# A change to a kernel

A Trainium2 kernel in raw Bass. Each change is traced through the code before it is run; then its result is given, and at the end why.

## The inputs

From the reference program:

~~~python
D_MODEL = 1024
BATCH = 1
SEQ = 512
DEPTH = 1
MEM_LEN = 256
EPS = 1e-6
S5_WIDTH = 512
S5_GROUP = 16
S5_GROUPS = S5_WIDTH // S5_GROUP
S5_STATE = 64
SGU_WIDTH = 1024
SGU_HEADS = 8
SGU_HEAD_DIM = SGU_WIDTH // SGU_HEADS
CHUNK = 128
XATTN_HEADS = 4
XATTN_HEAD_DIM = D_MODEL // XATTN_HEADS
D_FF = ((8 * D_MODEL // 3 + 255) // 256) * 256
OFF_U = S5_WIDTH
OFF_V = OFF_U + SGU_WIDTH
OFF_GA = OFF_V + SGU_WIDTH
OFF_GB = OFF_GA + D_MODEL
IN_COLS = OFF_GB + D_MODEL
DEPTH_2 = 2
HEAD_DIM = 64
BLOCK = 128
ROPE_THETA = 10000.0
FOX_HEADS = 8
DSA_HEADS = 8
IDX_HEADS = 4
IDX_DIM = 64
DSA_TOPK_MAX = 256
RET_HEADS = 8
SWA_Q_HEADS = 8
SWA_KV_HEADS = 2
SWA_WINDOW = 128
N_BRANCH = 4
BRANCH_WIDTH = 8 * HEAD_DIM
D_FF_2 = 2816
CONV_WIDTH = 3
N_IN = sum(COL_SIZES)
_drawn_inputs = setup_inputs
def setup_inputs(seed=0):
    out = dict(first_inputs(seed))
    for name, value in second_inputs(seed + 1).items():
        if name != "x":
            out[name + "_2"] = value
    return out
def setup_inputs(seed=0):
    import zlib
    import numpy as np
    out = dict(_drawn_inputs(seed))
    spreads = {}
    factors = {'s5_lam_re': 64.0,
     'sgu_ln_g': 6.073,
     'sgu_ln_b': 6.312,
     'sgu_bias': 3.577,
     'xattn_norm_g': 8.0,
     'mem_norm_g': 6.455,
     'forget_bias_2': 31.544,
     'ret_norm_2': 5.306,
     'attn_sinks_2': 59.47,
     'conv_b_2': 4.88,
     'final_norm_2': 7.737,
     'ffn_norm_g': 6.608,
     'ffn_norm_2': 3.678}
    for name, (base, spread) in spreads.items():
        noise = np.random.default_rng([zlib.crc32(name.encode()), seed]).standard_normal(out[name].shape)
        drawn = base * np.exp(spread * noise) if base else spread * noise
        out[name] = __import__('jax').numpy.asarray(drawn.astype(out[name].dtype))
    for name, factor in factors.items():
        out[name] = (out[name] * factor).astype(out[name].dtype)
    return out
~~~

## The kernel

This version passes the check below. Parts that the changes do not touch are left out, as marked.

~~~python
from contextlib import ExitStack
import numpy as np
import concourse.bass as bass
from concourse import mybir
ALU = mybir.AluOpType
ACT = mybir.ActivationFunctionType
F32 = mybir.dt.float32
F32R = mybir.dt.float32r
AXX = mybir.AxisListType.X
P = 128
T = 512
NB = T // P
D = 1024
KD = D // P
# ... lines 15 to 46 left out
LAYER = [[("mix1", 8, 4), ("mix2", 8, 4), ("qB", 8, 1), ("qA", 8, 1), ("kA", 8, 1), ("vA", 8, 1),
          ("qC", 8, 1), ("kC", 8, 1), ("vC", 8, 1), ("gC", 8, 1), ("qD", 8, 1)],
         ("loop", 2, [(f"{s}{n}", u, 1) for n in range(4) for s, u in (("gt", 8), ("br", 4))]),
         [("wo0", 8, 1), ("wo1", 8, 1)],
         ("loop", 5, [("upa", 8, 2), ("upb", 8, 2)]), [("upc", 8, 2), ("dn0", 22, 1), ("dn1", 22, 1)]]
def pad_units(parts):
    n = sum((p[1] if p[0] == "loop" else 1) * sum(u for _, u, _ in (p[2] if p[0] == "loop" else p))
            for p in parts)
    return parts + [[(None, -n % SLOTS, 0)]]
PRIMED = 1
class Ring:
    def __init__(self):
        self.slot, self.split, self.before, self.landed, self.units = {}, {}, {}, {}, {}
        self.room, self.split_room = {}, {}
        at = before = 0
# ... lines 62 to 95 left out
JOBS_LAYER = ["vecs", "ss_at", "mix1", "mix2", "ix1", "ix2", "ix3", "qB", "qA", "kA", "lf", "vA",
              "ft", "fb0", "fb1", "tA", "tB", "qC", "kC", "vC", "gC", "tC", "qD", "tD",
              (2, [f"{s}{n}" for n in range(4) for s in ("gt", "br")]), "wo0", "wo1", "ss_ff",
# ... lines 99 to 102 left out
        self.half, self.before = {}, {}
# ... lines 104 to 137 left out
N_CONSTS = sum(n for _, n in CONSTS)
def constants():
# ... lines 140 to 152 left out
    return np.ascontiguousarray(np.concatenate([np.asarray(tables[n], f32) for n in [n for n, _ in CONSTS] + ["iota"]], axis=1))
# ... lines 154 to 156 left out
def two_blocks(nc, I, out):
    ring, jobs = Ring(), Jobs()
    ds = bass.ds
    with ExitStack() as ctx:
# ... lines 161 to 166 left out
        S = Signals()
# ... lines 168 to 179 left out
        C, at = {}, 0
# ... lines 181 to 189 left out
        small = sb("small", 160)
# ... lines 191 to 250 left out
        gate_b, merged_b = [A(8192, 4, T), A(21296, 4, T)], A(13104, KD, T)
# ... lines 252 to 260 left out
        def turned_blocks(blocks):
            return [(j, b, k0, at) for j in range(NB) for b, k0, n, _, at in blocks if k0 <= j * P < k0 + n]
        def nth_head(br, l):
            return l * (4 * H) + ("fox", "dsa", "ret", "swa").index(br) * H
        def nth_soft(br, l):
            return l * (3 * H) + ("fox", "dsa", "swa").index(br) * H
# ... lines 267 to 272 left out
        for name, reps, after in (("aga", 2, "awo0"), ("aupa", 5, "aupc"), ("bgt0", 2, "bwo0"), ("bupa", 5, "bupc")):
# ... lines 274 to 281 left out
        def _(sp):
# ... lines 283 to 307 left out
            def up(first, second, r0, g):
                return lambda u: [(slice(0, 256), first[ds(r0 + u * P, P), ds(g * 256, 256)]),
# ... lines 310 to 319 left out
            with sp.Fori(0, LAYERS) as l:
                r = l * D
                sp.wait_ge(S["vecs_turned"], 1)
                sp.wait_ge(S["merged_b"], PRIMED + l * 6)
# ... lines 324 to 366 left out
        def _(pe):
# ... lines 368 to 409 left out
            pe.sem_inc(S["s5_out"], PRIMED)
# ... lines 411 to 450 left out
            with pe.Fori(0, 2) as c:
# ... lines 452 to 462 left out
                def out_of_states(t):
                    e, d, j = t // 8, t % 8 // 4, t % 4
                    pe.wait_ge(S["s5_back_dve"], c * 16 + t + 1)
                    pe.wait_ge(S["s5_back_pool"], PRIMED + c * 16 + t + 1)
                    if t % 8 == 0:
                        pe.wait_ge(S["s5_y_read"], PRIMED + c * 2)
# ... lines 469 to 481 left out
            pe.wait_ge(S["s5_y_read"], PRIMED + 4)
# ... lines 483 to 566 left out
            with pe.Fori(0, LAYERS) as l:
                o = fill("bvecs", l)
                pe.wait_ge(S["layer_vecs_loaded"], l * (16 * 8) + 16 * 8)
                pe.transpose(o[:, 0:W_ROWS1], vrow[0:W_ROWS1, 0, :], ident[0:W_ROWS1, 0:W_ROWS1])
                pe.transpose(o[:, W_ROWS1:W_ROWS1 + W_ROWS2], vrow[0:W_ROWS2, 1, :], ident[0:W_ROWS2, 0:W_ROWS2])\
                  .then_inc(S["layer_vecs_turned"], 1)
                square_sum("bss_at", l)
                linear("bmix1", stream, l, ready=normed("bss_at", l))
                linear("bmix2", stream, l, tokens=NB, cols=MIX2)
                pe.wait_ge(S["roped"], PRIMED + l * 5 + 1)
                pe.wait_ge(S["kk_copied"], l * 2 + 1)
                for b in range(1, NB):
                    o = fill(f"bix{b}", l)
                    n = (b + 1) * P
                    for h in range(4):
                        r0 = HD * (h % 2)
                        mm = pe.matmul(o[:, h * T:h * T + n], mix1[r0:r0 + HD, h // 2, b * P:b * P + P],
                                       kII[r0:r0 + HD, 0:n], start=True, stop=True)
                    mm.then_inc(S["index_dots"], 1)
                for name in ("bqB", "bqA", "bkA"):
                    linear(name, stream, l)
                o = fill("blf", l)
                read_out(pe, "bmix2", l)
                for b in range(NB):
                    mm = pe.transpose(o[0:H, b * P:b * P + P], mix2[:, b, MF:MF + H], ident)
                mm.then_inc(S["forget_turned"], 1)
                linear("bvA", stream, l, tokens=NB)
                o = fill("bft", l)
                pe.wait_ge(S["forget_sum"], l + 1)
                for b in range(NB):
                    if b == 0:
                        plain(pe)
                    mm = pe.transpose(o[:, b * H:b * H + H], fF[0:H, b * P:b * P + P], ident[0:H, 0:H])
                mm.then_inc(S["forget_turned"], 1)
                for g in range(2):
                    o = fill(f"bfb{g}", l)
                    for h in range(4):
                        mm = pe.matmul(o[:, h * T:h * T + T], onehot[0:H, 4 * g + h, :], fF[0:H, :], start=True, stop=True)
                    mm.then_inc(S["forget_spread"], 1)
                def attend(br, blocks, keys, values, after):
                    for name in after:
                        pe.wait_ge(drained[jobs.half[name[0]]], jobs.nth(name[0], l, name[1]))
                    def scores(i, p):
                        h = i * 2 + p
                        pe.wait_ge(S["heads_staged"], nth_head(br, l) + h + 1)
                        pe.wait_ge(S["heads_scores_read"], PRIMED + nth_head(br, l) + h)
                        for b, k0, n, at, _ in blocks:
                            mm = pe.matmul(ps[0][:, at:at + n], qz[:, p, b * P:b * P + P], keys(i, k0, n),
                                           start=True, stop=True)
                        mm.then_inc(S["heads_scores"], 1)
                    turned = turned_blocks(blocks)
# ... lines 618 to 624 stand in the diff
                        mm.then_inc(S["heads_turned"], 1)
# ... lines 626 to 631 stand in the diff
                                mm = pe.matmul(ps[1][:, 3 * T + b * HD:3 * T + b * HD + HD], probT[:, n * P:n * P + P],
                                               values(j, i, p), start=(n == mine[0][0]), stop=(n == mine[-1][0]))
                        mm.then_inc(S["heads_out"], 1)
                    scores(0, 0)
                    scores(0, 1)
                    with pe.Fori(0, 3) as i:
                        head(i, 0, False)
                        head(i, 1, False)
                    head(3, 0, True)
                    head(3, 1, True)
                    pe.wait_ge(S["heads_out_read"], PRIMED + nth_head(br, l) + H)
                def turn_out(name):
                    o = fill(name, l)
                    for c in range(NB):
                        for b in range(NB):
                            mm = pe.transpose(o[:, c * T + b * P:c * T + b * P + P], otm[:, b, c * P:c * P + P], ident)
                    mm.then_inc(S["y_turned"], 1)
                attend("fox", causal, lambda i, k0, n: K[:, ds(i, 1), k0:k0 + n].rearrange("p a b -> p (a b)"),
                       lambda j, i, p: V[:, j, ds(i * P + p * HD, HD)], (("btA", 0), ("btB", 0)))
                turn_out("btA")
                attend("dsa", causal, lambda i, k0, n: kBB[:, k0:k0 + n],
                       lambda j, i, p: mix2[:, j, MVB:MVB + HD], (("btB", 0), ("bqC", 0)))
                turn_out("btB")
                for name in ("bqC", "bkC"):
                    linear(name, stream, l)
                linear("bvC", stream, l, tokens=NB)
                for name in ("bgC", "btC"):
                    pe.wait_ge(drained[jobs.half[name]], jobs.nth(name, l))
                pe.wait_ge(S["roped"], PRIMED + l * 5 + 4)
                read_out(pe, "bvC", l)
                def ret_scores(i, p):
                    h = i * 2 + p
                    pe.wait_ge(S["heads_staged"], nth_head("ret", l) + h + 1)
                    pe.wait_ge(S["heads_scores_read"], PRIMED + nth_head("ret", l) + h)
                    for j, n, at, _ in forward:
                        mm = pe.matmul(ps[0][:, at:at + n], qz[:, p, j * P:j * P + P],
                                       Q[:, ds(i, 1), j * P:T].rearrange("p a b -> p (a b)"), start=True, stop=True)
                    mm.then_inc(S["heads_scores"], 1)
                def ret_out(i, p):
                    h = i * 2 + p
                    pe.wait_ge(S["heads_scores_read"], PRIMED + nth_head("ret", l) + h + 1)
                    pe.wait_ge(S["heads_out_read"], PRIMED + nth_head("ret", l) + h)
                    for b in range(NB):
                        for j in range(b + 1):
                            at = forward[j][3] + (b - j) * P
                            mm = pe.matmul(ps[1][:, 3 * T + b * HD:3 * T + b * HD + HD], logit[:, p, at:at + P],
                                           V[:, j, ds(i * P + p * HD, HD)], start=(j == 0), stop=(j == b))
                    mm.then_inc(S["heads_out"], 1)
                ret_scores(0, 0)
                with pe.Fori(0, 3) as i:
                    ret_scores(i, 1)
# ... lines 683 to 688 left out
                pe.wait_ge(S["heads_out_read"], PRIMED + nth_head("ret", l) + H)
# ... lines 690 to 694 left out
                attend("swa", window, lambda i, k0, n: kDD[:, ds(i // 2, 1), k0:k0 + n].rearrange("p a b -> p (a b)"),
# ... lines 696 to 722 left out
        def _(act):
# ... lines 724 to 752 left out
            def root(name, l=0, n=T):
                act.wait_ge(S["summed"], nth_norm(name, l))
                evac(rms[:, 0:n], ps[jobs.half[name]][:, 0:n], jobs.half[name], ACT.Sqrt, bias=eps, scale=1.0 / D)
# ... lines 756 to 787 left out
            act.activation(R[13], R[11], ACT.Sin, bias=half_pi[0:32, :], scale=-TWO_PI).then_inc(S["s5_circle"], 1)
# ... lines 789 to 810 left out
            with act.Fori(0, 2) as c:
                act.wait_ge(S["s5_out"], PRIMED + c * 16)
# ... lines 813 to 824 left out
                for t in range(16):
# ... lines 826 to 828 left out
                    if t >= 3:
                        act.wait_ge(S["s5_back_dve"], c * 16 + t - 2)
                        act.wait_ge(S["s5_back_pool"], PRIMED + c * 16 + t - 2)
                    act.activation(trig[:, t % 3, 1, :], turn[:, p, :], ACT.Sin, scale=TWO_PI)
                    act.wait_ge(S["s5_abs"], c * 16 + t + 1)
                    act.activation(trig[:, t % 3, 0, :], whole[:, p, :], ACT.Sin, bias=half_pi, scale=-TWO_PI)\
# ... lines 835 to 838 left out
            act.wait_ge(S["s5_y_read"], PRIMED + 4)
# ... lines 840 to 869 left out
            act.activation(stat[:, 56:60], stat[:, 48:56].rearrange("p (a b) -> p a b", b=2)[:, :, 1], ACT.Sqrt, bias=eps)\
# ... lines 871 to 924 left out
            def x_exp(h):
                act.wait_ge(S["x_max"], h + 1)
                p, half = h % 2, jobs.half[f"axs{h}"]
                for b in range(NB):
                    ins = act.activation(xp[:, p, b, :], ps[half][:, b * M:b * M + M], ACT.Exp, scale=float((D // 4) ** -0.5),
                                         bias=stat[:, 64 + 4 * p + b:65 + 4 * p + b], accum_out=stat[:, 72 + 4 * p + b:73 + 4 * p + b])
# ... lines 931 to 987 left out
            with act.Fori(0, LAYERS) as l:
# ... lines 989 to 997 left out
                def rope_read(name, dst, turn_no):
                    done(act, name, l)
                    act.wait_ge(S["roped"], PRIMED + l * 5 + turn_no)
# ... lines 1001 to 1003 left out
                        ins = act.activation(part[r:r + 32, :, :], banks(h)[r ^ 32:(r ^ 32) + 32, :, :], ACT.Copy)
                    ins.then_inc(drained[h], 1)
                others("bmix1", l)
                ahead("bmix2", l, cols=MIX2)
                rope_read("bmix1", mix1, 0)
                others("bmix2", l, cols=MIX2)
                ahead("bqB", l)
                done(act, "bmix2", l)
                h = jobs.half["bmix2"]
                evac(mix2, banks(h, w=MIX2), h)
                act.wait_ge(S["roped"], PRIMED + l * 5 + 1)
                for r in (0, HD):
                    act.activation(kBB[r:r + HD, :], mix1[0:HD, 2, :], ACT.Copy)
                    ins = act.activation(kII[r:r + HD, :], mix1[HD:P, 2, :], ACT.Copy)
                ins.then_inc(S["kk_copied"], 1)
                for b in range(1, NB):
                    act.wait_ge(S["index_dots"], l * 3 + b)
                    act.wait_ge(S["index_scored"], PRIMED + l * 3 + b - 1)
                    h = jobs.half[f"bix{b}"]
                    evac(relu[:, :, 0:(b + 1) * P], banks(h, w=(b + 1) * P), h, ACT.Relu)
                others("bqB", l)
                ahead("bqA", l)
                rope_read("bqB", qB, 1)
                others("bqA", l)
                ahead("bkA", l)
                done(act, "bqA", l)
                evac(Q, banks(jobs.half["bqA"]), jobs.half["bqA"])
                others("bkA", l)
                ahead("bvA", l)
                done(act, "bkA", l)
                evac(K, banks(jobs.half["bkA"]), jobs.half["bkA"])
                act.wait_ge(S["forget_turned"], l * 2 + 1)
                h = jobs.half["blf"]
                evac(fx[0:H, :], ps[h][0:H, 0:T], h, ACT.Identity, bias=fbias[0:H, :])
                read_out(act, "blf", l)
                steps = Chain(act, S["forget_step"], l * 2)
                steps(act.activation(fe[0:H, :], fx[0:H, :], ACT.Abs))
                steps(act.activation(fe[0:H, :], fe[0:H, :], ACT.Exp, scale=-1.0))
                act.activation(fe[0:H, :], fe[0:H, :], ACT.Ln, bias=ones[0:H, 0:1]).then_inc(S["forget_log"], 1)
                others("bvA", l)
                ahead("bqC", l)
                done(act, "bvA", l)
                evac(V, banks(jobs.half["bvA"]), jobs.half["bvA"])
                act.wait_ge(S["forget_turned"], l * 2 + 2)
                h = jobs.half["bft"]
                evac(ftm[:, :, :], ps[h][:, 0:NB * H].rearrange("p (b h) -> p b h", h=H), h)
                for g in range(2):
                    act.wait_ge(S["forget_spread"], l * 2 + g + 1)
                    h = jobs.half[f"bfb{g}"]
                    evac(fb[:, 4 * g:4 * g + 4, :], banks(h), h)
                def stage(br, src, i, p, scale=HD ** -0.5):
                    act.activation(qz[HD * p:HD * p + HD, p, :], src[HD * p:HD * p + HD, ds(i, 1), :]
                                   .rearrange("p a b -> p (a b)"), ACT.Copy, scale=scale).then_inc(S["heads_staged"], 1)
                def attend(br, blocks, src, sinks=False):
                    def exps(i, p):
                        h = i * 2 + p
                        act.wait_ge(S["heads_scores_read"], PRIMED + nth_head(br, l) + h + 1)
                        if sinks:
                            act.activation(stat[:, 88 + 4 * p:92 + 4 * p], stat[:, 64 + 4 * p:68 + 4 * p], ACT.Exp,
                                           bias=sink[:, ds(h, 1)])
                        for b, _, n, _, at in blocks:
                            ins = act.activation(logit[:, p, at:at + n], logit[:, p, at:at + n], ACT.Exp,
                                                 bias=stat[:, 64 + 4 * p + b:65 + 4 * p + b],
                                                 accum_out=stat[:, 72 + 4 * p + b:73 + 4 * p + b])
                        ins.then_inc(S["heads_probs"], 1)
                    n = len(turned_blocks(blocks)) * P
                    def head(i, p, last):
                        h = i * 2 + p
                        if not last:
                            act.wait_ge(S["heads_scores"], nth_head(br, l) + h + 1)
                            stage(br, src, i + 1, p)
                        act.wait_ge(S["heads_turned"], nth_soft(br, l) + h + 1)
                        act.activation(probT[:, 0:n], ps[1][:, 0:n], ACT.Copy).then_inc(S["heads_turned_read"], 1)
                        if p == 0:
                            exps(i, 1)
                        elif not last:
                            exps(i + 1, 0)
                    stage(br, src, 0, 0)
                    stage(br, src, 0, 1)
                    exps(0, 0)
                    with act.Fori(0, 3) as i:
                        head(i, 0, False)
                        head(i, 1, False)
                    head(3, 0, True)
                    head(3, 1, True)
                def turn_out(name, k, high):
                    act.wait_ge(S["y_turned"], l * 4 + k)
                    act.activation(high, banks(jobs.half[name]), ACT.Copy).then_inc(S["y_high"], 1)
                read_out(act, "bqA", l)
                attend("fox", causal, Q)
                turn_out("btA", 1, yAH)
                act.wait_ge(S["roped"], PRIMED + l * 5 + 2)
                attend("dsa", causal, qB)
                turn_out("btB", 2, yBH)
                others("bqC", l)
                ahead("bkC", l)
                rope_read("bqC", Q, 2)
                others("bkC", l)
                ahead("bvC", l)
                rope_read("bkC", K, 3)
                others("bvC", l)
                ahead("bgC", l)
                done(act, "bvC", l)
                evac(V, banks(jobs.half["bvC"]), jobs.half["bvC"])
                def ret_stage(i, p):
                    h = i * 2 + p
                    stage("ret", K, i, p)
                    act.activation(decay[:, p, :], C["dist"], ACT.Exp, scale=C["logdecay"][:, ds(h, 1)])\
                        .then_inc(S["ret_decay"], 1)
                def ret_head(i, p, last):
                    h = i * 2 + p
                    if not last:
                        act.wait_ge(S["heads_scores"], nth_head("ret", l) + h + 1)
                        act.wait_ge(S["heads_scores_read"], PRIMED + nth_head("ret", l) + h + 1)
                        ret_stage(i + 1, p)
                    act.wait_ge(S["heads_out"], nth_head("ret", l) + h + 1)
                    act.activation(otm[:, :, ds(i * P + p * HD, HD)], ps[1][:, 3 * T:3 * T + NB * HD]
                                   .rearrange("p (b d) -> p b d", d=HD), ACT.Copy).then_inc(S["heads_out_read"], 1)
                act.wait_ge(S["roped"], PRIMED + l * 5 + 4)
                ret_stage(0, 0)
                ret_stage(0, 1)
                with act.Fori(0, 3) as i:
                    ret_head(i, 0, False)
                    ret_head(i, 1, False)
                ret_head(3, 0, True)
                ret_head(3, 1, True)
                act.wait_ge(S["group_centred"], l + 1)
                act.activation(gsq, otm, ACT.Square).then_inc(S["group_squared"], 1)
                act.wait_ge(S["group_var"], l + 1)
                act.activation(stat[:, 0:32], stat[:, 32:64], ACT.Sqrt, bias=eps, scale=1.0 / HD).then_inc(S["group_std"], 1)
                others("bgC", l)
                ahead("bqD", l)
                done(act, "bgC", l)
                evac(gC, banks(jobs.half["bgC"]), jobs.half["bgC"], ACT.Silu)
# ... lines 1138 to 1146 left out
                act.wait_ge(S["roped"], PRIMED + l * 5 + 5)
# ... lines 1148 to 1160 left out
                for c in range(2):
                    act.wait_ge(S["merged_b"], PRIMED + l * 6 + 3 * c + 3)
                    act.activation(merged_bH[c], merged_b[:, 4 * c:4 * c + 4, :], ACT.Copy).then_inc(S["merged_b_high"], 1)
                others("bwo0", l)
                ahead("bwo1", l)
                others("bwo1", l)
                ahead("bupa", l)
                read_out(act, "bwo0", l)
                read_out(act, "bwo1", l)
                square("bss_ff")
                root("bss_ff", l)
                round_norm("bss_ff", l)
                def conv_last(name, g, p, i=0):
                    done(act, name, l, i)
                    act.wait_ge(S["ff_split"], NG + l * NG + g - 1)
                    h = jobs.half[name]
                    for j in range(4):
                        ch = g * 2 + (j if j < 2 else NF + j - 2)
                        ins = act.activation(conv[:, p, j, :], ps[h][:, j * T:j * T + T], ACT.Identity,
                                             scale=vec[:, ds(ch + W_C2, 1)], bias=vec[:, ds(ch + W_CB, 1)])
                    ins.then_inc(S["conv_begun"], 1)
                def silu_b(name, g, p, i=0):
                    read_out(act, name, l, i)
                    act.activation(conv[:, p, 0:2, :], conv[:, p, 0:2, :], ACT.Silu).then_inc(S["silu_b"], 1)
                def round_ff_b(g, p):
                    act.wait_ge(S["ff_ready"], l * NG + g + 1)
                    round_ff(conv[:, p, 0:2, :], g)
                others("bupa", l)
                with act.Fori(0, 5) as i:
                    ahead("bupb", l, i)
                    conv_last("bupa", i * 2, 0, i)
                    others("bupb", l, i)
                    silu_b("bupa", i * 2, 0, i)
                    ahead("bupa", l, i + 1)
                    conv_last("bupb", i * 2 + 1, 1, i)
                    round_ff_b(i * 2, 0)
                    others("bupa", l, i + 1)
                    silu_b("bupb", i * 2 + 1, 1, i)
                    round_ff_b(i * 2 + 1, 1)
                ahead("bdn0", l)
                conv_last("bupc", NG - 1, 0)
                round_units("bdn0", l, 0, range(SPLITS, 7), 512)
                silu_b("bupc", NG - 1, 0)
                round_ff_b(NG - 1, 0)
                round_units("bdn0", l, 0, range(7, NF), 512)
                ahead("bdn1", l)
                others("bdn1", l)
            read_out(act, "bdn0", LAYERS - 1)
            read_out(act, "bdn1", LAYERS - 1)
            square("css_fin")
            root("css_fin")
            for g in range(2):
                act.wait_ge(S["out_turned"], g + 1)
                h = jobs.half[f"cout{g}"]
                evac(o_out[:, :, 512 * g:512 * g + 512], banks(h), h)
        @block.vector
        def _(dve):
            link = Chain(dve, S["dve_step"])
            for name in ("heads_scores_read", "heads_out_read", "s5_y_read", "roped", "index_scored", "merged_b"):
                dve.sem_inc(S[name], PRIMED)
            dve.memset(eps, EPS).then_inc(S["constants_set"], 1)
            dve.memset(half_pi, float(np.pi / 2)).then_inc(S["constants_set"], 1)
            def inverse_root(name, l=0, n=T):
                read_out(dve, name, l)
                dve.reciprocal(rms[:, 0:n], rms[:, 0:n]).then_inc(S["rstd"], 1)
                dve.wait_ge(S["rstd"], nth_norm(name, l))
            def norm(name, buf, gains, n=T):
                inverse_root(name, 0, n)
                for k in range(KD):
                    ins = dve.scalar_tensor_tensor(out=buf[:, k, :], in0=buf[:, k, :], scalar=gains[:, k:k + 1],
                                                   in1=rms[:, 0:n], op0=ALU.mult, op1=ALU.mult)
                ins.then_inc(S["normed"], 1)
            def split_norm(name, gains, l=0):
                inverse_root(name, l)
                first = split_chunks(name, l)
                def whole_chunk(k):
                    dve.scalar_tensor_tensor(out=sq[:, k, :], in0=hT[:, k, :], scalar=gains[:, k:k + 1], in1=rms[:, :],
                                             op0=ALU.mult, op1=ALU.mult).then_inc(S["normed_chunk"], 1)
                whole_chunk(0)
                whole_chunk(1)
                for k in range(KD):
                    dve.wait_ge(S["normed_high"], first + k + 1)
                    dve.tensor_tensor(nL[:, k, :], sq[:, k, :], plainly(nH[:, k, :]), ALU.subtract).then_inc(S["normed_split"], 1)
                    if k + 2 < KD:
                        whole_chunk(k + 2)
            def rest(part, whole_value, high):
                return dve.tensor_tensor(part, whole_value, plainly(high), ALU.subtract)
            def add_back(name, g, l=0):
                done(dve, name, l)
                h = jobs.half[name]
                dve.tensor_tensor(hT[:, 4 * g:4 * g + 4, :], hT[:, 4 * g:4 * g + 4, :], banks(h), ALU.add)\
                   .then_inc(drained[h], 1)
            def wide(v, n):
                return v.unsqueeze(2).to_broadcast([v.shape[0], v.shape[1], n])
            read_out(dve, "avecs")
            norm("ass_mem", mT, vec0[:, V_MEM:V_MEM + KD], n=M)
            split_norm("ass_mix", vec0[:, V_MIX:V_MIX + KD])
            R = [row[0:32, n, :] for n in range(24)]
            lre, lim, lr, theta, k, r, sin, cos, nr, li, den, t1, t2 = (R[n] for n in (4, 5, 10, 8, 9, 1, 12, 13, 14, 15, 16, 17, 18))
            step = row[0:32, 7, 0:2].unsqueeze(2).to_broadcast([32, 2, STATE])
            def halves(v):
                return v.rearrange("p (g s) -> p g s", s=STATE)
            dve.wait_ge(S["s5_loaded"], 48)
            dve.wait_ge(S["s5_step"], 1)
            dve.tensor_tensor(halves(lr), halves(lre), step, ALU.mult).then_inc(S["s5_exponent"], 1)
            link(dve.tensor_tensor(halves(theta), halves(lim), step, ALU.mult))
            link(dve.tensor_scalar(k, theta, INV_2PI, ROUND, ALU.mult, ALU.add))
            link(dve.tensor_scalar(k, k, ROUND, None, ALU.subtract))
            link(dve.scalar_tensor_tensor(out=t1, in0=k, scalar=-C1, in1=theta, op0=ALU.mult, op1=ALU.add))
            link(dve.scalar_tensor_tensor(out=t2, in0=k, scalar=-C2, in1=t1, op0=ALU.mult, op1=ALU.add))
            dve.tensor_scalar(r, t2, INV_2PI, None, ALU.mult).then_inc(S["s5_phase"], 1)
            link(dve.tensor_tensor(t1, lre, lre, ALU.mult))
            link(dve.tensor_tensor(t2, lim, lim, ALU.mult))
# ... lines 1274 to 1301 left out
            with dve.Fori(0, 2) as c:
# ... lines 1303 to 1308 left out
                def rotate(t):
                    dve.wait_ge(S["s5_driven"], c * 16 + t + 1)
                    dve.wait_ge(S["s5_trig"], c * 16 + t + 1)
                    dve.wait_ge(S["s5_out"], PRIMED + c * 16 + (t - 2 if t >= 3 else 0))
# ... lines 1313 to 1316 left out
                def scan(t):
                    p, d = t % 2, t % 8 // 4
                    dve.wait_ge(S["s5_z"], c * 16 + t + 1)
                    dve.wait_ge(S["s5_back_pool"], PRIMED + c * 16 + (t - 1 if t >= 2 else 0))
# ... lines 1321 to 1331 left out
                def output(e):
                    dve.wait_ge(S["s5_out"], PRIMED + c * 16 + 8 * e + 8)
                    u = uT[:, ds(c * 2 + e, 1), :].rearrange("p a b -> p (a b)")
                    dve.scalar_tensor_tensor(out=u, in0=u, scalar=vec0[:, ds(c * 2 + (e + V_D), 1)], in1=ps[1][:, e * T:e * T + T],
                                             op0=ALU.mult, op1=ALU.add).then_inc(S["s5_y_read"], 1)
# ... lines 1337 to 1457 left out
            dve.wait_ge(S["normed"], WHOLE_NORMS["ass_fin"])
            with dve.Fori(0, LAYERS) as l:
                read_out(dve, "bvecs", l)
                split_norm("bss_at", vec[:, W_AT:W_AT + KD], l)
                def rope(name, buf, n):
                    read_out(dve, name, l)
                    turned = Chain(dve, S["rope_step"], l * 10 + n * 2)
                    cos, sin = (C[x].unsqueeze(1).to_broadcast([P, NB, T]) for x in ("cos", "sin"))
                    turned(dve.tensor_tensor(buf, buf, cos, ALU.mult))
                    turned(dve.tensor_tensor(part, part, sin, ALU.mult))
                    dve.tensor_tensor(buf, buf, part, ALU.add).then_inc(S["roped"], 1)
                    dve.wait_ge(S["roped"], PRIMED + l * 5 + n + 1)
                rope("bmix1", mix1, 0)
                read_out(dve, "bmix2", l)
                wi = stat[:, 96:112].rearrange("p (b h) -> p b h", h=4)
                dve.tensor_scalar(wi, mix2[:, :, MW:MW + 4], float(4 ** -0.5 * 64 ** -0.5), None, ALU.mult)\
                   .then_inc(S["index_weights"], 1)
                dve.wait_ge(S["index_weights"], l + 1)
                steps = Chain(dve, S["index_step"], l * 12)
                for b in range(1, NB):
                    n = (b + 1) * P
                    read_out(dve, f"bix{b}", l)
                    steps(dve.tensor_scalar(score[b], relu[:, 0, 0:n], wi[:, b, 0:1], None, ALU.mult))
                    for h in range(1, 4):
                        steps(dve.scalar_tensor_tensor(out=score[b], in0=relu[:, h, 0:n], scalar=wi[:, b, h:h + 1],
                                                       in1=score[b], op0=ALU.mult, op1=ALU.add))
                    dve.tensor_tensor(score[b], score[b], C["cmask"][:, T - n:T], ALU.add).then_inc(S["index_scored"], 1)
                assert steps.n == 12
                dve.wait_ge(S["index_scored"], PRIMED + l * 3 + 3)
                plain(dve)
                with dve.Fori(0, TOPK // 8) as r:
                    taken = Chain(dve, S["topk_step"], l * (6 * TOPK // 8) + r * 6)
                    best = [None] + [stat[:, 112 + 8 * (b - 1):120 + 8 * (b - 1)] for b in range(1, NB)]
                    for b in range(1, NB):
                        plain(dve)
                        taken(dve.max(best[b], score[b]))
                    for b in range(1, NB):
                        plain(dve)
                        taken(dve.match_replace(score[b], best[b], score[b], GONE))
                dve.tensor_copy(selb[:, 0:P], C["cmask"][:, T - P:T])
                for b in range(1, NB):
                    at = causal[b][4]
                    ins = dve.tensor_scalar(selb[:, at:at + (b + 1) * P], score[b], GONE, NEG, ALU.not_equal, ALU.mult)
                ins.then_inc(S["selected"], 1)
                dve.wait_ge(S["selected"], l + 1)
                rope("bqB", qB, 1)
                dve.wait_ge(S["forget_log"], l + 1)
                dve.tensor_copy(onehot[0:H, :, :], ident[0:H, 0:H].unsqueeze(2).to_broadcast([H, H, P]))
                steps = Chain(dve, S["forget_sum_step"], l * 2)
                steps(dve.tensor_scalar(fx[0:H, :], fx[0:H, :], 0.0, None, ALU.min))
                steps(dve.tensor_tensor(fx[0:H, :], fx[0:H, :], fe[0:H, :], ALU.subtract))
# ... lines 1509 to 1529 stand in the diff
                                                           ALU.add, ALU.max, mx[:, b:b + 1])
                        ins.then_inc(S["heads_max"], 1)
                        dve.wait_ge(S["heads_max"], nth_soft(br, l) + h + 1)
                        if sinks:
                            dve.tensor_scalar(mx, mx, sink[:, ds(h, 1)], None, ALU.max).then_inc(S["sink_max"], 1)
                            dve.wait_ge(S["sink_max"], l * H + h + 1)
                        dve.tensor_scalar(mx, mx, -1.0, None, ALU.mult).then_inc(S["heads_scores_read"], 1)
                    def head(i, p, last):
                        h = i * 2 + p
                        if not last:
                            scores(i + 1, p)
                        dve.wait_ge(S["heads_out"], nth_head(br, l) + h + 1)
                        total = stat[:, 72 + 4 * p:76 + 4 * p]
                        if sinks:
                            dve.tensor_tensor(total, total, stat[:, 88 + 4 * p:92 + 4 * p], ALU.add).then_inc(S["sink_sum"], 1)
                            dve.wait_ge(S["sink_sum"], l * H + h + 1)
                        dve.reciprocal(stat[:, 80 + 4 * p:84 + 4 * p], total).then_inc(S["heads_inverse"], 1)
                        dve.wait_ge(S["heads_inverse"], nth_soft(br, l) + h + 1)
# ... lines 1548 to 1555 stand in the diff
                    head(3, 0, True)
                    head(3, 1, True)
                def y_rest(name, k, part, high):
                    dve.wait_ge(S["y_high"], l * 4 + k)
                    h = jobs.half[name]
                    rest(part, banks(h), high).then_inc(drained[h], 1)
                read_out(dve, "bft", l)
                read_out(dve, "bfb0", l)
                read_out(dve, "bfb1", l)
                attend("fox", causal, lambda b, k0, n, to, h: C["cmask"][:, T - n:T])
                y_rest("btA", 1, yAL, yAH)
                attend("dsa", causal, lambda b, k0, n, to, h: selb[:, to:to + n])
                y_rest("btB", 2, yBL, yBH)
                rope("bqC", Q, 2)
                rope("bkC", K, 3)
                def ret_decayed(i, p):
                    h = i * 2 + p
                    dve.wait_ge(S["ret_decay"], l * H + h + 1)
                    dve.wait_ge(S["heads_scores"], nth_head("ret", l) + h + 1)
                    for j, n, at, to in forward:
                        ins = dve.tensor_tensor(logit[:, p, to:to + n], ps[0][:, at:at + n], decay[:, p, 0:n], ALU.mult)
                    ins.then_inc(S["heads_scores_read"], 1)
                plain(dve)
                with dve.Fori(0, 4) as i:
                    ret_decayed(i, 0)
                    ret_decayed(i, 1)
                dve.wait_ge(S["heads_out_read"], PRIMED + nth_head("ret", l) + H)
                grouped = otm.rearrange("p b (h d) -> p (b h) d", d=HD)
                mean, var = stat[:, 0:32], stat[:, 32:64]
                steps = Chain(dve, S["group_step"], l * 3)
                steps(dve.tensor_reduce(mean, grouped, AXX, ALU.add))
                steps(dve.tensor_scalar(mean, mean, 1.0 / HD, None, ALU.mult))
                dve.tensor_tensor(grouped, grouped, wide(mean, HD), ALU.subtract).then_inc(S["group_centred"], 1)
                dve.wait_ge(S["group_squared"], l + 1)
                dve.tensor_reduce(var, gsq.rearrange("p b (h d) -> p (b h) d", d=HD), AXX, ALU.add).then_inc(S["group_var"], 1)
                dve.wait_ge(S["group_std"], l + 1)
                steps(dve.reciprocal(mean, mean))
                dve.tensor_tensor(grouped, grouped, wide(mean, HD), ALU.mult).then_inc(S["group_normed"], 1)
                read_out(dve, "bgC", l)
                dve.wait_ge(S["y_turned"], l * 4 + 3)
                h = jobs.half["btC"]
                for c in range(NB):
                    ins = dve.scalar_tensor_tensor(out=gC[:, c, :], in0=ps[h][:, c * T:c * T + T], scalar=vec[:, W_RET + c:W_RET + c + 1],
                                                   in1=gC[:, c, :], op0=ALU.mult, op1=ALU.mult)
                ins.then_inc(drained[h], 1)
                read_out(dve, "btC", l)
                dve.wait_ge(S["y_high"], l * 4 + 3)
                rest(yCL, gC, yCH).then_inc(S["yc_split"], 1)
                rope("bqD", qD, 4)
                attend("swa", window, lambda b, k0, n, to, h: C["band"][:, 2 * P - n:2 * P], sinks=True)
                y_rest("btD", 4, yDL, yDH)
                with dve.Fori(0, 2) as c:
                    for n in range(4):
# ... lines 1609 to 1611 left out
                        sums = merged_b[:, ds(c * 4, 4), :]
# ... lines 1613 to 1615 left out
                        if n:
                            dve.tensor_tensor(sums, sums, gate, ALU.add).then_inc(S["merged_b"], 1)
                            dve.wait_ge(S["merged_b"], PRIMED + l * 6 + c * 3 + n)
                        dve.sem_inc(drained[h], 1)
                for c in range(2):
                    dve.wait_ge(S["merged_b_high"], l * 2 + c + 1)
                    rest(merged_bL[:, 4 * c:4 * c + 4, :], merged_b[:, 4 * c:4 * c + 4, :], merged_bH[c]).then_inc(S["merged_b_split"], 1)
# ... lines 1623 to 1649 left out
        def _(pool):
# ... lines 1651 to 1656 left out
            pool.sem_inc(S["s5_back_pool"], PRIMED)
# ... lines 1658 to 1691 left out
            pool.wait_ge(S["s5_y_read"], PRIMED + 4)
# ... lines 1693 to 1753 left out
~~~

## The check

Each version is built for the chip and then run in the instruction-level simulator with its race detector on. The run must end, and the outputs must be finite and agree with the reference within bounds. A version can fail by a data race, a semaphore race, a deadlock, NaN or inf, wrong values, a read of memory that it has not written, or a refusal by the build. The simulator fills memory that was never written with NaN and refuses most reads of bytes that still belong to an earlier tile.

## Change 1, to the kernel above

~~~diff
--- before.py
+++ after.py
@@ -618,7 +618,6 @@
                     def head(i, p, last):
                         h = i * 2 + p
                         pe.wait_ge(S["heads_probs"], nth_soft(br, l) + h + 1)
-                        pe.wait_ge(S["heads_out_read"], PRIMED + nth_head(br, l) + h)
                         for n, (j, b, k0, at) in enumerate(turned):
                             mm = pe.transpose(ps[1][:, n * P:n * P + P],
                                               logit[:, p, at + j * P - k0:at + j * P - k0 + P], ident)
@@ -626,6 +625,7 @@
                         if not last:
                             scores(i + 1, p)
                         pe.wait_ge(S["heads_turned_read"], nth_soft(br, l) + h + 1)
+                        pe.wait_ge(S["heads_out_read"], PRIMED + nth_head(br, l) + h)
                         for b in range(NB):
                             mine = [(n, j) for n, (j, bb, _, _) in enumerate(turned) if bb == b]
                             for n, j in mine:
@@ -1509,21 +1509,21 @@
                 dve.tensor_tensor_scan(fF[0:H, :], ones[0:H, 0:1].to_broadcast([H, T]), fx[0:H, :], 0.0, ALU.mult, ALU.add)\
                    .then_inc(S["forget_sum"], 1)
                 def attend(br, blocks, bias, sinks=False):
-                    def scores(i, p):
+                    def scores(i, p, first=False):
                         h = i * 2 + p
                         mx = stat[:, 64 + 4 * p:68 + 4 * p]
-                        dve.wait_ge(S["heads_scores"], nth_head(br, l) + h + 1)
-                        biases = {}
-                        for b, k0, n, at, to in blocks:
-                            biases[b] = bias(b, k0, n, to, h)
-                            if br == "fox":
+                        biases = {b: bias(b, k0, n, to, h) for b, k0, n, _, to in blocks}
+                        if br == "fox":
+                            if not first:
+                                dve.wait_ge(S["heads_turned"], nth_soft(br, l) + h - 1)
+                            for b, k0, n, at, to in blocks:
                                 ins = dve.scalar_tensor_tensor(out=logit[:, p, to:to + n], in0=biases[b], scalar=ftm[:, b, ds(h, 1)],
                                                                in1=fb[:, ds(h, 1), k0:k0 + n].rearrange("p a b -> p (a b)"),
                                                                op0=ALU.add, op1=ALU.subtract)
                                 biases[b] = logit[:, p, to:to + n]
-                        if br == "fox":
                             ins.then_inc(S["fox_biased"], 1)
                             dve.wait_ge(S["fox_biased"], l * H + h + 1)
+                        dve.wait_ge(S["heads_scores"], nth_head(br, l) + h + 1)
                         plain(dve)
                         for b, k0, n, at, to in blocks:
                             ins = dve.tensor_tensor_reduce(logit[:, p, to:to + n], ps[0][:, at:at + n], biases[b], 1.0, -3e38,
@@ -1548,8 +1548,8 @@
                         dve.tensor_tensor(otm[:, :, ds(i * P + p * HD, HD)],
                                           ps[1][:, 3 * T:3 * T + NB * HD].rearrange("p (b d) -> p b d", d=HD),
                                           wide(stat[:, 80 + 4 * p:84 + 4 * p], HD), ALU.mult).then_inc(S["heads_out_read"], 1)
-                    scores(0, 0)
-                    scores(0, 1)
+                    scores(0, 0, True)
+                    scores(0, 1, True)
                     with dve.Fori(0, 3) as i:
                         head(i, 0, False)
                         head(i, 1, False)
~~~

### Trace

1. Hunks in order.
 - PE `head`: the wait `heads_out_read >= PRIMED + nth_head(br, l) + h` leaves its place before the transposes.
 - PE `head`: the same wait returns after `heads_turned_read`, before the output matmuls. Touched: ps[1], `logit`, `probT`, `heads_turned`.
 - DVE `scores`: gains `first`. The fox bias writes into `logit[:, p, ...]` now precede the `heads_scores` wait and follow `heads_turned >= nth_soft(br, l) + h - 1` unless `first`.
 - DVE prologue: `scores(0, 0, True)` and `scores(0, 1, True)`.

2. Do the earlier transposes hit a PSUM bank that DVE still reads? The causal blocks give 1+2+3+4 = 10 transposes of 128 fp32 columns, so columns 0 to 1279. The window blocks give fewer. At 512 columns a bank, this is banks 0, 1 and half of 2 of ps[1]. The output sits at `3 * T + b * HD`, columns 1536 to 1791, bank 3. DVE reads `ps[1][:, 3 * T:3 * T + NB * HD]`, the same bank 3. No bank is shared, so neither the bytes nor the bank rule is broken.

3. Is bank 3 still protected against overwriting? The output matmuls of head h wait for `PRIMED + nth_head + h`, so the DVE multiplication of head h-1 has completed. For h = 0 all earlier heads are read; for h = 7, heads 0 to 6. The moved wait does this job.

4. Are banks 0 to 2 and `probT` protected? Before transposes h+1 PE has passed `heads_turned_read >= nth_soft + h + 1`, so ACT's copy of head h is over. ACT overwrites `probT` for head h+1 after `heads_turned >= nth_soft + h + 2`, posted by the last transpose of h+1. The output matmuls of h were issued earlier on PE, and the Trainium skill's TensorE page states that matmuls complete in program order. The reads of `probT` are therefore over.

5. Fox bias, slot reuse: DVE writes `logit` slot p for head h+2 inside `head(h)`. The wait there is `heads_turned >= nth_soft + (h+2) - 1 = nth_soft + h + 1`. Head 2 waits for 1 (transposes of head 0 done), head 4 for 3 (head 2 done), head 7 for 6 (head 5 done). These transposes read the slot after ACT's exps of that head, ordered by `heads_probs`. The slot is free on each trip.

6. Fox bias, first two heads: no `heads_turned` wait. `ftm` and `fb` are covered by `read_out(dve, "bft", l)`, `"bfb0"` and `"bfb1"`. In layer 1 the previous swa transposes lie behind work DVE has already consumed (`y_rest("btD", ...)` follows the turned output, which PE issued after the attention). Whether `logit` shares bytes with another buffer is in left-out lines and is not judged. Within DVE, `fox_biased >= l * H + h + 1` separates the bias writes from `tensor_tensor_reduce`.

7. Can the new waits close a cycle? DVE in `head(0)` needs transposes of head 0; these need `heads_probs` 1, so ACT `exps(0, 0)`, so `heads_scores_read` at PRIMED + 1, posted in the DVE prologue. PE's `scores(1, 0)` (head 2) needs PRIMED + 2, also from the prologue. DVE for head 2 then gets both. PE's output of head 1 needs PRIMED + 1 of `heads_out_read`, which needs the output of head 0, already issued. In the middle, DVE scores of head 5 need transposes of head 3, independent of DVE's own later work. No cycle appears.

8. What else did the removed early wait order? `heads_turned` of head h+1 used to carry the fact that DVE had finished head h. Which instructions relied on it? ACT `exps` writes the statistics: `accum_out=stat[:, 72 + 4 * p + b:73 + 4 * p + b]`. DVE reads them in `head`: `total = stat[:, 72 + 4 * p:76 + 4 * p]`, then `dve.reciprocal(stat[:, 80 + 4 * p:84 + 4 * p], total)`. There are two slots p, so head h+2 overwrites the sums of head h.

9. Numbers for head 0 against head 2 (fox, l = 0, nth bases 0).
 - DVE `head(0, 0)`: `scores(1, 0)` handles head 2 and its last instruction posts `heads_scores_read` to PRIMED + 3. Only then does DVE wait for `heads_out >= 1` and read stat[72:76] by the reciprocal.
 - ACT `head(0, 1)` is h = 1: it waits for `heads_scores >= 2`, stages head 3, waits for `heads_turned >= 2`, copies `probT`, then calls `exps(1, 0)`, which waits for `heads_scores_read >= PRIMED + 3` and writes stat[72:76].
 - PE: transposes 0, scores 2, output 0 (`heads_out` 1), transposes 1 (`heads_turned` 2).

10. Does anything place DVE's reciprocal of head 0 before ACT's write of head 2?
 - `heads_scores_read` PRIMED + 3 is posted before the reciprocal in DVE's order, so it says nothing of it.
 - `heads_turned` 2 used to imply `heads_out_read >= PRIMED + 1`, which follows the reciprocal. After the change transposes 1 need only `heads_probs >= 2` and PE's earlier waits; output 0 needs `heads_out_read >= PRIMED + 0`, which the priming satisfies.
 - `heads_scores` 2 and the staging of head 3 come from earlier work. `heads_probs` and `heads_turned_read` are ACT's own posts.
 No wait leads from the reciprocal to ACT's accumulator write. `heads_out` 1 only shows that PE finished, not that DVE has read the sums.

11. Middle trip, h = 3: DVE reads stat[76:80] after `heads_out` 4, having posted PRIMED + 6 earlier. ACT's exps of head 5 needs `heads_turned` 5 (transposes 4) and `heads_scores_read` PRIMED + 6. PE's last proven DVE point is `heads_out_read >= PRIMED + 3`, which covers head 2 only. The gap repeats. For the last pair, h = 5 against head 7, `exps(3, 1)` in ACT `head(3, 0, True)` waits for `heads_turned` 7; the proven point is head 4. Same gap.

12. Other branches: dsa and swa use the same PE `head`, ACT `exps` and statistics. With sinks, ACT also writes `stat[:, 88 + 4 * p:92 + 4 * p]` in `exps`, before the exponentials, while DVE's `total + stat[88...]` of two heads earlier may still be pending. That is a second form of the same fault. The ret branch has its own code and is untouched.

13. Is the maximum slot stat[64 + 4p] endangered too? DVE writes it for head h+2 after `heads_scores`, and PE's scores of h+2 are issued after transposes h, which waited for `heads_probs` of h. ACT's reads of head h are finished, so this one is sound.

14. Weighing: PSUM banks, `probT`, `logit` slots and the new waits hold. The sums in stat[72:80] lose the only path that ordered DVE's read before ACT's overwrite two heads later. ACT must also do a copy first, so values may often survive, but the ordering is missing on every schedule and the race detector should meet it in the first fox attention. A wrong denominator would be the weaker, timing-dependent result. Forecast: a data race between ACT's `accum_out` write and DVE's `reciprocal` read.

Verdict before the run: it fails with a data race (chance of passing: 5 in 100).

### Result

The version failed with a data race.

~~~text
RaceCondition: Single-core race (core 0)
WRITE(small) without proper synchronization with prior op READ(small) which is DVE instruction #699, but this WRITE is only synchronized with DVE instructions through #698.
Prior Instruction I-17089 : DVE Reciprocal wait:S[heads_out]>=R[DVE_tmp_17086] out=[dt.float32@small_set+82:[[160, 128], [1, 4]]] in=[dt.float32@small_set+74:[[160, 128], [1, 4]]]  update:S[heads_inverse]++1
Current Instruction I-13952 : ACT Activation wait:S[heads_scores_read]>=R[Activation_tmp_13949] out=[dt.float32@arena_set+13360:[[27776, 128], [1, 128]], dt.float32@small_set+74:[[160, 128], [1, 1]]] in=[dt.float32@arena_set+13360:[[27776, 128], [1, 128]], dt.float32@small_set+66:[[160, 128], [1, 1]], 1, 0] func=ActivationFunctionType.Exp 
~~~

## Trying a fix

Step 10 found this: ACT's `accum_out` write at small+74 is ordered only through DVE #698, while `dve.reciprocal`, DVE #699, reads it. A repair must order reuse after that read; a wait in ACT `exps` also covers the sink sums of step 12 and keeps the early transposes.

~~~diff
--- before.py
+++ after.py
@@ -1059,4 +1059,5 @@
                         h = i * 2 + p
                         act.wait_ge(S["heads_scores_read"], PRIMED + nth_head(br, l) + h + 1)
+                        act.wait_ge(S["heads_out_read"], PRIMED + nth_head(br, l) + h - 1)
                         if sinks:
                             act.activation(stat[:, 88 + 4 * p:92 + 4 * p], stat[:, 64 + 4 * p:68 + 4 * p], ACT.Exp,
~~~

Before `exps` of head h, the new count requires head h-2's final multiplication, which follows its reciprocal and sink addition. That output precedes transposes h-1 and needs nothing from `exps` h, so no cycle appears. The first count is zero, which is harmless. The remaining risk is the earlier fox bias write: `logit` lies in the arena, and layer 1 could expose sharing in left-out lines. A pass is much more likely. Chance of passing: 88 in 100.

The patched version passed the check.

The pass confirms that the added wait in `exps` closes the reported race, and no second failure showed; the patched version was not run on a chip. It cures the fault. The wait also holds `exps` for the multiplication of head h-2, though its reciprocal would do for the sums, so that overlap is given up. The early transposes stay. The layer 1 sharing of `logit` in the forecast was a guess at left-out lines.

## Why change 1 failed

Two slots of statistics need the read of head h before the write of head h+2. In the passing kernel, the transposes of h+1 waited for `heads_out_read` to reach PRIMED + nth_head + h + 1, a count that follows the reciprocal of h, and `heads_turned` carried it to ACT. The skill's architecture page says engines are independent and unsynced access is a real hazard, so a chip could divide by wrong sums, depending on timing.

The trace in hindsight. The forecast was right. Steps 8 to 10 decided it: they asked what the moved wait had carried to ACT. The counts of step 11 also hold: PRIMED + 6, `heads_turned` 5, and PRIMED + 3 covering head 2. The result settles the missing order, but names neither head nor branch, so "in the first fox attention" stays likely. The second form in step 12, on `stat[:, 88 + 4 * p:92 + 4 * p]`, occurs only with sinks; the patched version lacks it, since the new wait stands before that write. Steps 2 and 6 rested partly on left-out lines: the block lists and the `btD` turn.

To carry over. When a wait moves later on one engine, list what its old place passed on to third engines through the increments that follow it, and check every reused slot between its last read and the write that reuses it; here that is the read for head h and the write for head h+2.
